# A change to a kernel

A Trainium2 kernel in Tile. Each change is traced through the code before it is run; then its result is given, and at the end why.

## The inputs

From the reference program:

~~~python
D_MODEL = 2048
BATCH = 1
SEQ = 256
DEPTH = 1
CTX_LEN = 256
GRID_W = 64
ATTN_HEADS = 8
ATTN_HEAD_DIM = 64
ATTN_VALUE_DIM = 2 * ATTN_HEAD_DIM
ATTN_WIDTH = ATTN_HEADS * ATTN_VALUE_DIM
QK_WIDTH = 2 * ATTN_HEADS * ATTN_HEAD_DIM
ROPE_THETA = 10000.0
Q_BLOCK = 128
POOL_WINDOWS = (2, 4, 8, 16)
POOL_GROUPS = len(POOL_WINDOWS)
POOL_WIDTH = D_MODEL // 2
POOL_GROUP_DIM = POOL_WIDTH // POOL_GROUPS
N_BRANCHES = 2
D_FF = 4 * D_MODEL
EPS = 1e-6
Q_OFF = 0
K_OFF = Q_OFF + QK_WIDTH
V_OFF = K_OFF + QK_WIDTH
P_OFF = V_OFF + ATTN_WIDTH
G_OFF = P_OFF + POOL_WIDTH
IN_WIDTH = G_OFF + N_BRANCHES * D_MODEL
kernel_name = "hybrid_diffattn_pool_dit_layer"
_drawn_inputs = setup_inputs
def setup_inputs(seed: int = 0) -> dict:
    key = jax.random.key(seed)
    ks = jax.random.split(key, 24)
    f32 = jnp.float32
    def nrm(k, shape, scale):
        return jax.random.normal(k, shape, f32) * scale
    return {
        "x": nrm(ks[0], (BATCH, SEQ, D_MODEL), 1.0),
        "c": nrm(ks[1], (BATCH, D_MODEL), 1.0),
        "ctx": nrm(ks[2], (BATCH, CTX_LEN, D_MODEL), 1.0),
        "c_ctx": nrm(ks[3], (D_MODEL,), 1.0),
        "w_mod": nrm(ks[4], (DEPTH, D_MODEL, 6 * D_MODEL), D_MODEL ** -0.5),
        "b_mod": nrm(ks[5], (DEPTH, 6 * D_MODEL), 0.02),
        "norm_attn_w": 1.0 + nrm(ks[6], (DEPTH, D_MODEL), 0.1),
        "w_in": nrm(ks[7], (DEPTH, D_MODEL, IN_WIDTH), D_MODEL ** -0.5),
        "q_norm_w": 1.0 + nrm(ks[8], (DEPTH, ATTN_HEAD_DIM), 0.1),
        "k_norm_w": 1.0 + nrm(ks[9], (DEPTH, ATTN_HEAD_DIM), 0.1),
        "lambda_q1": nrm(ks[10], (DEPTH, ATTN_HEAD_DIM), 0.1),
        "lambda_k1": nrm(ks[11], (DEPTH, ATTN_HEAD_DIM), 0.1),
        "lambda_q2": nrm(ks[12], (DEPTH, ATTN_HEAD_DIM), 0.1),
        "lambda_k2": nrm(ks[13], (DEPTH, ATTN_HEAD_DIM), 0.1),
        "subln_w": 1.0 + nrm(ks[14], (DEPTH, ATTN_VALUE_DIM), 0.1),
        "pool_w": nrm(ks[15], (DEPTH, POOL_GROUPS, POOL_GROUP_DIM, POOL_GROUP_DIM), POOL_GROUP_DIM ** -0.5),
        "pool_scale": 1.0 + nrm(ks[16], (DEPTH, POOL_WIDTH), 0.1),
        "w_a_up": nrm(ks[17], (DEPTH, ATTN_WIDTH, D_MODEL), ATTN_WIDTH ** -0.5),
        "w_b_up": nrm(ks[18], (DEPTH, POOL_WIDTH, D_MODEL), POOL_WIDTH ** -0.5),
        "w_o": nrm(ks[19], (DEPTH, D_MODEL, D_MODEL), D_MODEL ** -0.5),
        "norm_mlp_w": 1.0 + nrm(ks[20], (DEPTH, D_MODEL), 0.1),
        "w_ff1": nrm(ks[21], (DEPTH, D_MODEL, D_FF), D_MODEL ** -0.5),
        "w_ff2": nrm(ks[22], (DEPTH, D_FF, D_MODEL), D_FF ** -0.5),
    }
def setup_inputs(seed=0):
    import zlib
    import numpy as np
    out = dict(_drawn_inputs(seed))
    spreads = {}
    factors = {'q_norm_w': 4.508,
     'k_norm_w': 3.719,
     'lambda_q1': 200.0,
     'lambda_q2': 158.096,
     'lambda_k2': 8.0}
    for name, (base, spread) in spreads.items():
        noise = np.random.default_rng([zlib.crc32(name.encode()), seed]).standard_normal(out[name].shape)
        drawn = base * np.exp(spread * noise) if base else spread * noise
        out[name] = __import__('jax').numpy.asarray(drawn.astype(out[name].dtype))
    for name, factor in factors.items():
        out[name] = (out[name] * factor).astype(out[name].dtype)
    return out
~~~

## The kernel

This version passes the check below.

~~~python
import math
from functools import partial
from contextlib import ExitStack
import numpy as np
import concourse.bass as bass
import concourse.tile as tile
from concourse import mybir
from concourse._compat import with_exitstack
F32 = mybir.dt.float32
F32R = mybir.dt.float32r
AF = mybir.ActivationFunctionType
ALU = mybir.AluOpType
AX = mybir.AxisListType
P = 128
D = 2048
KT = D // P
T = 256
NH = 8
EPS = 1e-6
LAM0 = 0.8 - 0.6 * math.exp(0.0)
SQ_MAX = 3.39e38
SUM_MAX = 3.385e38
EVERY = 4.4
WINDOWS = (2, 4, 8, 16)
PRM = {}
_o = 0
for _n, _w in (("ident", 128), ("c", 16), ("cc", 16), ("bca", 16), ("bsa", 16), ("nw", 16),
               ("pscale", 8), ("subln", 1), ("edge", 60), ("quads", 2)):
    PRM[_n] = (_o, _o + _w)
    _o += _w
PRM_W = _o
PRQ = {}
_o = 0
for _n, _w in (("cos", 128), ("sin", 128), ("wq", 64), ("wk", 64), ("lq1", 64), ("lk1", 64),
               ("lq2", 64), ("lk2", 64)):
    PRQ[_n] = (_o, _o + _w)
    _o += _w
PRQ_W = _o
@with_exitstack
def layer(ctx: ExitStack, tc, a, out):
    nc = tc.nc
    pool = ctx.enter_context(tc.tile_pool(name="sb", bufs=1))
    psum = ctx.enter_context(tc.tile_pool(name="ps", bufs=8, space=bass.MemoryType.PSUM))
    pe, gp = nc.tensor, nc.gpsimd
    pin = tc.keep_in_program_order
    ordered = [False]
    ordered_pe = [False]
    class Engine:
        def __init__(self, engine, flag):
            self.engine = engine
            self.flag = flag
        def __getattr__(self, name):
            emit = getattr(self.engine, name)
            return (lambda *a, **k: pin(emit(*a, **k))) if self.flag[0] else emit
    act, vec, pe, sp = Engine(nc.scalar, ordered), Engine(nc.vector, ordered), Engine(nc.tensor, ordered_pe), nc.sync
    def bank(name):
        return psum.tile([P, 512], F32, tag="ps", name=name)
    def work(name, shape=None, dt=F32):
        return pool.tile(shape or [P, 512], dt, tag="w2", name=name, bufs=9)
    def s16(name, shape, dt=F32):
        return pool.tile(shape, dt, tag="s16", name=name, bufs=7)
    def s8(name, shape, dt=F32):
        return pool.tile(shape, dt, tag="s8", name=name, bufs=2)
    def small(name, n):
        return pool.tile([P, 16], F32, tag="sm", name=name, bufs=12)[:, 0:n]
    def pairtile(name):
        return s16(name, [P, 2, 8, T], F32R)
    late = [None]
    credit = [0.0]
    credit_rate = [0.0]
    waiting = []
    def later(n, fn):
        waiting.append([n, fn])
    def tick():
        for w in waiting:
            w[0] -= 1
        while waiting:
            due = [w for w in waiting if w[0] <= 0]
            if not due:
                break
            waiting.remove(due[0])
            due[0][1]()
    def flush():
        while waiting:
            waiting.pop(0)[1]()
    def raw_chunk(src, n=1024):
        raw = pool.tile([P, n], F32, tag="raw", name="raw", bufs=5)
        sp.dma_start(raw, src)
        return raw
    def chain(*gens):
        for g in gens:
            yield from g
    stream = []
    def plan(name, *idx, rate=0.0):
        stream.append(((name,) + idx, rate))
    for f in range(KT):
        for i in range(4):
            plan("w_m", f, i)
            if (f, i) == (9, 0):
                plan("prq")
        if f % 2 == 0:
            plan("w_k", 0, f // 2)
            plan("w_q", 0, f // 2)
        if f == 1:
            for i in range(4):
                plan("cT", i)
    for n, g, rate in (("w_v", 0, 1.5), ("w_q", 1, 1.0), ("w_k", 1, 1.5), ("w_v", 1, 1.5)):
        for ch in range(8):
            plan(n, g, ch, rate=rate)
    for g in range(4):
        for i in range(4):
            plan("w_p", 2 * g + i // 2, i % 2, rate=1.0)
            if g > 1 and i == 1:
                plan("pool_w", g - 2)
    for g in range(4):
        for n, nk in (("w_gb_in", 8), ("w_b", 4), ("w_ga_in", 8), ("w_a", 4)):
            for ch in range(nk):
                plan(n, g, ch, rate=0.42)
                if g == 0 and n == "w_gb_in" and ch in (1, 7):
                    plan("pool_w", 2 if ch == 1 else 3)
    for g in range(4):
        for ch in range(8):
            plan("w_o", g, ch, rate=0.25 if g < 3 else 0.0)
            if g == 0:
                plan("x", ch // 4, ch % 4)
    for b in range(9):
        if b == 0:
            for k in range(KT):
                plan("w_ff1a", k, rate=0.25 if k > 3 else 0.0)
        elif b < 8:
            for i in range(16):
                plan("w_ff1", 8 * b - 8 + i // 2, i % 2, rate=0.25)
        for g in range(4 if b > 0 else 0):
            for ch in range(4):
                plan("w_ff2", b - 1, g, ch, rate=0.25)
    AHEAD = 2
    FIRST_AHEAD = 3
    x1s = []
    first = []
    def x1_tile():
        if not x1s:
            x1s.append(s16("x1", [P, 2, D]))
        return x1s[0]
    loaded = []
    done = [0]
    wide = [None]
    def mod_raw(f, i):
        if f % 2 == 0:
            return pool.tile([P, 1024], F32, tag="raw", name="raw", bufs=5)
        if i > 1:
            return pool.tile([P, 1024], F32, tag="aT", name="raw", bufs=2)
        if i == 0:
            wide[0] = s8("raw", [P, 2, 1024])
        return wide[0][:, i, :]
    def load_next():
        key, rate = stream[len(loaded)]
        src = a[key[0]]
        for i in key[1:]:
            src = src[i]
        if key[0] == "prq":
            nc.sync.dma_start(prq, src)
            loaded.append((key, None, None))
            return
        if key[0] in ("cT", "x"):
            dst = cT[:, 4 * key[1]:4 * key[1] + 4, :] if key[0] == "cT" else x1_tile()[:, key[1], key[2] * 512:key[2] * 512 + 512]
            nc.sync.dma_start(dst, src)
            loaded.append((key, None, None))
            return
        n = src.shape[-1]
        if key[0] == "w_m":
            raw = mod_raw(*key[1:])
            sp.dma_start(raw, src)
            loaded.append((key, raw, raw))
            return
        raw = raw_chunk(src, n)
        if key == ("w_ff1a", 0):
            hi, lo = (pool.tile([P, n], F32R, tag="aT", name=nm, bufs=2) for nm in ("hi0", "lo0"))
        elif key == ("w_ff1a", 1):
            halves = [[work(nm, dt=F32R) for nm in ("hi1", "lo1")] for _ in range(2)]
            for h in range(2):
                split(*halves[h], raw[:, h * 512:h * 512 + 512])
            loaded.append((key, *zip(*halves)))
            return
        elif key[:2] == ("w_k", 0):
            if not first:
                first.append(s16("first", [P, 4, 1024], F32R))
            i = 2 * (key[2] % 2)
            hi, lo = first[0][:, i, :], first[0][:, i + 1, :]
        else:
            hi = pool.tile([P, n], F32R, tag="whi", name="whi", bufs=3)
            lo = pool.tile([P, n], F32R, tag="wlo", name="wlo", bufs=3)
        act.copy(hi, raw)
        vec.tensor_sub(lo, raw, hi.bitcast(F32))
        loaded.append((key, hi, lo))
        credit[0] += rate
        credit_rate[0] = rate
        while credit[0] >= 1.0:
            credit[0] -= 1.0
            if late[0] is not None:
                next(late[0], None)
    def wchunk(*key, ahead=AHEAD):
        while len(loaded) < min(done[0] + 1 + ahead, len(stream)) or loaded[done[0]][1] is None:
            if loaded and done[0] < len(loaded) and loaded[done[0]][1] is None:
                done[0] += 1
                continue
            load_next()
        got, hi, lo = loaded[done[0]]
        assert got == key, (got, key)
        loaded[done[0]] = None
        done[0] += 1
        tick()
        return hi, lo
    def split(hi, lo, src):
        act.copy(hi, src)
        vec.tensor_sub(lo, src, hi.bitcast(F32))
    def mm3(o, l_hi, l_lo, r_hi, r_lo, start, stop):
        pe.matmul(o, l_hi, r_hi, start=start, stop=False)
        pe.matmul(o, l_hi, r_lo, start=False, stop=False)
        pe.matmul(o, l_lo, r_hi, start=False, stop=stop)
    def rsq(v, n, div, tag=None):
        mk = (lambda nm: small(nm, n)) if n <= 16 else (lambda nm: work(nm, [P, n]))
        y = mk(tag or "rq_y")
        pin(act.activation(y, v, AF.Ln, scale=div * 2.0 ** -64, bias=epsb))
        act.activation(y, y, AF.Exp, scale=-0.5, bias=ebias)
        t = mk("rq_t")
        vec.scalar_tensor_tensor(t, y, -0.5 * div, y, ALU.mult, ALU.mult)
        vec.scalar_tensor_tensor(t, v, EPS / div, t, ALU.add, ALU.mult)
        vec.scalar_tensor_tensor(y, t, 1.5, y, ALU.add, ALU.mult)
        return y
    prm = pool.tile([P, PRM_W], F32, tag="prm", name="prm")
    prq = s8("prq", [P, PRQ_W])
    nc.sync.dma_start(prm, a["prm"])
    xT = s16("xT", [P, KT, T])
    cT = s16("cT", [P, KT, T])
    for i in range(4):
        nc.sync.dma_start(xT[:, 4 * i:4 * i + 4, :], a["xT"][i])
    def pr(name):
        lo, hi = PRM[name]
        return prm[:, lo:hi]
    def pq(name):
        lo, hi = PRQ[name]
        return prq[:, lo:hi]
    ident = pr("ident")
    ones = pool.tile([P, P], F32R, tag="ones", name="ones")
    vec.memset(ones.bitcast(F32), 1.0)
    ebias = pool.tile([P, 1], F32, tag="ebias", name="ebias")
    vec.memset(ebias, -32.0 * math.log(2.0))
    epsb = pool.tile([P, 1], F32, tag="epsb", name="epsb")
    vec.memset(epsb, EPS * 2.0 ** -64)
    mean = pool.tile([P, P], F32, tag="mean", name="mean")
    vec.memset(mean, 1.0 / P)
    sg = work("sg", [P, 32])
    act.activation(sg, prm[:, PRM["c"][0]:PRM["cc"][1]], AF.Sigmoid)
    tc.keep_in_program_order(act.preload_act_table_set("natural_log_exp_and_others"))
    sil = pool.tile([P, 2, KT], F32, tag="sil", name="sil")
    vec.tensor_mul(sil.rearrange("p a k -> p (a k)"), sg, prm[:, PRM["c"][0]:PRM["cc"][1]])
    cv = work("cv", [P, KT, 32])
    vec.memset(cv, 0.0)
    vec.tensor_copy(cv[:, :, 0:2], sil.rearrange("p a k -> p k a"))
    quads = pr("quads")
    vec.tensor_scalar(pr("bca"), pr("bca"), 1.0, None, ALU.add)
    bias2 = prm[:, PRM["bca"][0]:PRM["bsa"][1]].rearrange("p (a k) -> p a k", a=2)
    tabs = pool.tile([P, 4, 2, 64], F32, tag="tabs", name="tabs")
    wkt = pool.tile([P, 64], F32, tag="wkt", name="wkt")
    nlam = pool.tile([P, 1], F32, tag="nlam", name="nlam")
    sub8 = pool.tile([P, 1], F32, tag="sub8", name="sub8")
    vec.tensor_scalar(sub8, pr("subln"), 1.0 - LAM0, None, ALU.mult)
    def tables():
        vec.tensor_copy(wkt, pq("wk"))
        vec.tensor_scalar(pq("wq"), pq("wq"), 0.125, None, ALU.mult)
        for i, w in enumerate(("wq", "wk")):
            wv = pq(w)
            for t in range(2):
                vec.tensor_mul(tabs[:, 2 * i, t, :], pq("cos")[:, t * 64:t * 64 + 64], wv)
                so = tabs[:, 2 * i + 1, t, :].rearrange("p (a b f) -> p a b f", a=2, b=2)
                si = pq("sin")[:, t * 64:t * 64 + 64].rearrange("p (a b f) -> p a b f", a=2, b=2)
                wr = wv.rearrange("p (a b f) -> p a b f", a=2, b=2)
                for b in range(2):
                    vec.tensor_mul(so[:, :, b, :], si[:, :, b, :], wr[:, :, 1 - b, :])
        lm = work("lm", [P, 2, 64])
        lam2 = small("lam2", 2)
        for i in range(2):
            vec.tensor_mul(lm[:, i, :], pq(f"lq{i + 1}"), pq(f"lk{i + 1}"))
        vec.reduce_sum(lam2, lm, axis=AX.X)
        act.activation(lam2, lam2, AF.Exp)
        vec.tensor_sub(nlam, lam2[:, 1:2], lam2[:, 0:1])
        vec.tensor_scalar(nlam, nlam, -LAM0, None, ALU.add)
    hL = [pairtile(f"hL{i}") for i in range(2)]
    hC = [pairtile(f"hC{i}") for i in range(2)]
    def act_slice(tiles, k, part):
        return tiles[k // 8][:, part, k % 8, :]
    def both(tiles, k):
        return tiles[k // 8][:, :, k % 8, :]
    def tok(tiles, k, part, t):
        return tiles[k // 8][:, part, k % 8, t * P:t * P + P]
    def mod_tile(f, ps):
        raws = [wchunk("w_m", f, i, ahead=FIRST_AHEAD)[0] for i in range(4)]
        c = (f % 2) * T
        for i in range(4):
            for j in range(4):
                k = 4 * i + j
                pe.matmul(ps[32 * j:32 * j + 32, c:c + T], cv[:, k, :], raws[i][:, j * T:j * T + T],
                          start=k < 4, stop=k >= 12)
        rows = work("rows", [P, T])
        act.copy(rows, ps[:, c:c + T])
        return rows
    def mod_columns(f, rows):
        pt = bank("modT")
        for a in range(2):
            pe.matmul(pt[:, 2 * a:2 * a + 2], rows[:, a * P:a * P + P], quads, start=a == 0, stop=a == 1,
                      skip_group_check=True)
        col = small("col", 4)
        act.copy(col, pt[:, 0:4])
        c3 = col.rearrange("p (a c) -> p a c", a=2)
        vec.tensor_add(c3, c3, bias2[:, :, f:f + 1].broadcast_to([P, 2, 2]))
        vec.tensor_scalar(c3[:, 0, :], c3[:, 0, :], pr("nw")[:, f:f + 1], None, ALU.mult)
        return c3
    def hidden(f, t, c3):
        src, h = ((xT, hL), (cT, hC))[t]
        u = work("hw", [P, T])
        ht, k8 = h[f // 8], f % 8
        bias = c3[:, 1, t:t + 1]
        vec.scalar_tensor_tensor(u, src[:, f, :], c3[:, 0, t:t + 1], rms[t], ALU.mult, ALU.mult)
        act.activation(ht[:, 0, k8, :], u, AF.Identity, bias=bias)
        vec.scalar_tensor_tensor(ht[:, 1, k8, :], u, bias, ht[:, 0, k8, :].bitcast(F32), ALU.add, ALU.subtract)
    def tokens(nt):
        return [(hL, 0), (hL, 1), (hC, 0), (hC, 1)][:nt]
    def xmm(banks, toks, k, hi, lo, sl, first, last):
        for ps, (h, t) in zip(banks, toks):
            mm3(ps, tok(h, k, 0, t), tok(h, k, 1, t), hi[:, sl], lo[:, sl], first, last)
    def xstat(w, banks, toks, nk=8, last=1, more=0):
        for ch in range(nk - last + 1):
            n = last if ch == nk - last else 1
            chunks = [wchunk(*w, ch + i, ahead=max(AHEAD - i, more if i == last - 1 else 0)) for i in range(n)]
            order = [(i, kk, t) for i in range(n) for kk in range(2) for t in range(len(banks))]
            if ch == nk - last:
                order.sort(key=lambda o: o[2])
            groups = [order] if n == 1 else [[o for o in order if o[2] == t] for t in range(len(banks))]
            for group in groups:
                for part in range(2):
                    for i, kk, t in group:
                        k = 2 * (ch + i) + kk
                        h, tt = toks[t]
                        wt = chunks[i][part][:, kk * 512:kk * 512 + 512]
                        if part == 0:
                            pe.matmul(banks[t], tok(h, k, 0, tt), wt, start=k == 0, stop=False)
                            pe.matmul(banks[t], tok(h, k, 1, tt), wt, start=False, stop=False)
                        else:
                            pe.matmul(banks[t], tok(h, k, 0, tt), wt, start=False, stop=k == 2 * nk - 1)
            yield len(banks)
    turned = [0, 0]
    def qk_evac(ps, tt, g, dest, tab, wait):
        raw = work("qraw")
        act.copy(raw, ps)
        sq = work("qsq")
        act.activation(sq, ps, AF.Square)
        ss = small("qss", 8)
        vec.reduce_sum(ss, sq.rearrange("p (h d) -> p h d", d=64), axis=AX.X)
        r = rsq(ss, 8, 1.0 / 64)
        r3 = raw.rearrange("p (h d) -> p h d", d=64)
        vec.tensor_mul(r3, r3, r.unsqueeze(2).broadcast_to([P, 8, 64]))
        if tt < 2:
            sq3 = sq.rearrange("p (h d) -> p h d", d=64)
            for ax in range(2):
                for b in range(2):
                    o = ax * 32 + b * 16
                    i = ax * 32 + (1 - b) * 16
                    vec.tensor_mul(sq3[:, :, o:o + 16], r3[:, :, i:i + 16],
                                   tabs[:, tab + 1, tt, o:o + 16].unsqueeze(1).broadcast_to([P, 8, 16]))
            vec.tensor_mul(r3, r3, tabs[:, tab, tt, :].unsqueeze(1).broadcast_to([P, 8, 64]))
            gp.tensor_add(raw, raw, sq)
        else:
            vec.tensor_mul(r3, r3, wkt.unsqueeze(1).broadcast_to([P, 8, 64]))
        def turn():
            pt = bank("qkT")
            for i in range(4):
                pin(pe.transpose(pt[:, i * P:i * P + P], raw[:, i * P:i * P + P], ident))
            act.copy(dest[:, 4 * g:4 * g + 4, tt * P:tt * P + P], pt.rearrange("p (i t) -> p i t", t=P))
            turned[g] += 1
        later(wait, turn)
    def square_sums(src, eng, sb, i):
        sq = [work("sq") for _ in range(2)]
        for h in range(2):
            k = 4 * i + 2 * h
            xs = src[:, k:k + 2, :].rearrange("p a t -> p (a t)")
            act.activation(sq[h], xs, AF.Square)
        eng.tensor_add(sq[0], sq[0], sq[1])
        return lambda: [pin(pe.matmul(sb[:, 0:T], mean, sq[0][:, h * T:h * T + T], start=(i + h == 0), stop=(i + h == 4)))
                        for h in range(2)]
    fb = {}
    held = {}
    def products(n, k):
        w = "w_q" if n == "q" else "w_k"
        if w not in fb:
            fb[w] = [bank(f"{w}_{t}") for t in range(4 if n != "q" else 2)]
        hi, lo = held[w, k // 2]
        c = (k % 2) * 512
        for t in range(2):
            t4 = t + (2 if n == "kc" else 0)
            xmm([fb[w][t4]], [tokens(4)[t4]], k, hi, lo, slice(c, c + 512), k == 0, k == KT - 1)
    cols = {}
    total = []
    def context_squares(i):
        sq = [work("sq") for _ in range(2)]
        for h in range(2):
            act.activation(sq[h], cT[:, 4 * i + 2 * h:4 * i + 2 * h + 2, :].rearrange("p a t -> p (a t)"), AF.Square)
        vec.tensor_add(sq[0], sq[0], sq[1])
        if total:
            vec.tensor_add(total[0], total[0], sq[0])
        else:
            total.append(sq[0])
    def modulate(f, rows):
        cols[f] = mod_columns(f, rows)
        hidden(f, 0, cols[f])
        if f > 2:
            hidden(f, 1, cols[f])
    ordered_pe[0] = True
    sb = bank("ssq")
    for i in range(4):
        square_sums(xT, vec, sb, i)()
    rms = [rsq(sb[:, 0:T], T, P / D, "rms")]
    for f in range(KT):
        if f % 2 == 0:
            ps = bank("mod")
        rows = mod_tile(f, ps)
        if f % 2 == 0:
            for w in ("w_k", "w_q"):
                held[w, f // 2] = wchunk(w, 0, f // 2, ahead=FIRST_AHEAD)
        if f == 0:
            modulate(f, rows)
            products("kx", 0)
            products("q", 0)
        elif f == 1:
            modulate(f, rows)
            products("kx", 1)
            products("q", 1)
        elif f == 2:
            for i in range(4):
                context_squares(i)
            sq = total[0]
            vec.tensor_add(sq[:, 0:T], sq[:, 0:T], sq[:, T:2 * T])
            modulate(f, rows)
            sb = bank("ssq")
            pe.matmul(sb[:, 0:T], mean, sq[:, 0:T], start=True, stop=True)
            rms.append(rsq(sb[:, 0:T], T, P / D, "rms"))
            for k in range(3):
                hidden(k, 1, cols[k])
            products("kc", 0)
            products("kc", 1)
        else:
            products("kx", f - 1)
            modulate(f, rows)
            products("q", f - 1)
            products("kc", f - 1)
        if f == 10:
            tables()
    for n in ("kx", "q", "kc"):
        products(n, KT - 1)
    ordered_pe[0] = False
    kb, qb = fb["w_k"], fb["w_q"]
    qT = s8("qT", [P, NH, T])
    kT = s16("kT", [P, NH, 2 * T])
    for t in range(4):
        qk_evac(kb[t], t, 0, kT, 2, 3 + t)
    for t in range(2):
        qk_evac(qb[t], t, 0, qT, 0, 6 + t)
    ga_bc = s8("ga_bc", [P, D])
    mods = {}
    parts = []
    def late_gen():
        for name in ("ga", "cm", "sm", "gm"):
            if name == "ga":
                dst = ga_bc
            elif name == "gm":
                mods["gm"] = s8("gm_bc", [P, D])
                dst = mods["gm"]
            else:
                if "sb" not in mods:
                    mods["sb"] = s16("sb", [P, 2, D])
                dst = mods["sb"][:, 0 if name == "cm" else 1, :]
            for half in range(2):
                yield
                for part in parts:
                    if part in waiting:
                        waiting.remove(part)
                        part[1]()
                acc = pool.tile([P, 1024], F32, tag="macc", name="macc", bufs=1)
                gp.memset(acc, 0.0)
                nc.gpsimd.dma_start(acc[0:1, :], a["b_" + name][half])
                norm_w = []
                for k in range(KT):
                    raw = raw_chunk(a["w_" + name][half, k])
                    if name == "cm" and k == 8:
                        for q in range(2):
                            norm_w.append(work("nmw"))
                            nc.gpsimd.dma_start(norm_w[q], a["nmw"][2 * half + q])
                    later(2 if credit_rate[0] < 1 else 1, partial(late_part, acc, raw, k))
                    parts.append(waiting[-1])
                    if k == KT - 1:
                        o = dst[:, half * 1024:half * 1024 + 1024]
                        later(2 if credit_rate[0] < 1 else 1, partial(late_split, acc, norm_w, o))
                        parts.append(waiting[-1])
                    yield
    def late_part(acc, raw, k):
        pin(vec.scalar_tensor_tensor(acc, raw, sil[:, 0, k:k + 1], acc, ALU.mult, ALU.add))
    def late_split(acc, norm_w, o):
        for q in range(2):
            part = partial(late_half, q, acc, norm_w, o)
            if q == 0:
                part()
            else:
                later(2, part)
                parts.append(waiting[-1])
    def late_half(q, acc, norm_w, o):
        ah, al = work("ah", dt=F32R), work("al", dt=F32R)
        split(ah, al, acc[:, q * 512:q * 512 + 512])
        later(3, partial(late_sum, ah, al, norm_w[q] if norm_w else None, o[:, q * 512:q * 512 + 512]))
    def late_sum(ah, al, wr, o):
        ps = bank("late")
        pin(pe.matmul(ps, ones, ah, start=True, stop=False))
        pe.matmul(ps, ones, al, start=False, stop=True)
        if wr is not None:
            vec.scalar_tensor_tensor(o, ps, 1.0, wr, ALU.add, ALU.mult)
        else:
            act.copy(o, ps)
    late[0] = late_gen()
    v = s16("v", [P, 4, 1024])
    values = [0]
    def v_group(g):
        bs = [bank(f"v{g}_{t}") for t in range(4)]
        for ch, w in enumerate(xstat(("w_v", g), bs, tokens(4))):
            yield w if g == 0 or ch > 1 else 2 * ch
        for t in range(4):
            act.copy(v[:, t, g * 512:g * 512 + 512], bs[t])
        values[0] += 4
    def k_group(g):
        bs = [bank(f"k{g}_{t}") for t in range(4)]
        for ch, w in enumerate(xstat(("w_k", g), bs, tokens(4))):
            if ch < 7:
                yield w
        for t in range(4):
            qk_evac(bs[t], t, g, kT, 2, 3 + t)
        yield w
    def q_group(g):
        bs = [bank(f"q{g}_{t}") for t in range(2)]
        for _ in xstat(("w_q", g), bs, tokens(2)):
            yield 0
        for t in range(2):
            qk_evac(bs[t], t, g, qT, 0, 4 + t)
    oT = pairtile("oT")
    heads = [0]
    aTs = {}
    ob = {}
    def scores(h, qt):
        pp, mx, sm = [], small("mx", 2), small("sm2", 2)
        bs = []
        for p in range(2):
            ps = bank("sc")
            sl = slice(64 * p, 64 * p + 64)
            pe.matmul(ps, qT[sl, h, qt * P:qt * P + P], kT[sl, h, :], start=True, stop=True)
            vec.reduce_max(mx[:, p:p + 1], ps, axis=AX.X, negate=True)
            bs.append(ps)
        for p in range(2):
            e = work("e")
            act.activation(e, bs[p], AF.Exp, bias=mx[:, p:p + 1], accum_out=sm[:, p:p + 1])
            pp.append(e)
        r = small("rs", 2)
        vec.reciprocal(r, sm)
        vec.tensor_mul(r[:, 1:2], r[:, 1:2], nlam)
        act.activation(pp[1], pp[1], AF.Copy, scale=r[:, 1:2])
        vec.scalar_tensor_tensor(pp[0], pp[0], r[:, 0:1], pp[1], ALU.mult, ALU.add)
        return pp[0]
    def a_transpose(h, qt, at):
        if qt == 0:
            aTs[h] = pool.tile([P, 4, T], F32, tag="aT", name="aT", bufs=2)
        pt = bank("aTp")
        for i in range(4):
            pin(pe.transpose(pt[:, i * P:i * P + P], at[:, i * P:i * P + P], ident))
        act.copy(aTs[h][:, :, qt * P:qt * P + P], pt.rearrange("p (i t) -> p i t", t=P))
    def av(h):
        assert h < values[0]
        if h % 2 == 0:
            ob[h // 2] = bank("ob")
        ps = ob[h // 2]
        for kc in range(4):
            pe.matmul(ps[:, (h % 2) * T:(h % 2) * T + T], v[:, kc, h * P:h * P + P], aTs[h][:, kc, :],
                      start=(kc == 0), stop=(kc == 3))
        if h % 2 == 1:
            osb = work("osb")
            act.copy(osb, ps)
            sq = work("osq")
            act.activation(sq, ps, AF.Square)
            gp.tensor_scalar(sq, sq, SQ_MAX, None, ALU.min)
            def norm():
                sp = bank("osum")
                pin(pe.matmul(sp, mean, sq, start=True, stop=True))
                r = rsq(sp, 512, 1.0)
                vec.scalar_tensor_tensor(r, sp, SUM_MAX / P, r, ALU.is_lt, ALU.mult)
                vec.scalar_tensor_tensor(osb, osb, sub8, r, ALU.mult, ALU.mult)
                o2 = osb.rearrange("p (a t) -> p a t", t=T)
                split(oT[:, 0, h - 1:h + 1, :], oT[:, 1, h - 1:h + 1, :], o2)
                heads[0] += 2
            later(5, norm)
    def attention(h0, h1):
        units = [(h, qt) for h in range(h0, h1) for qt in range(2)]
        behind = []
        for u in units + [None, None]:
            while u and turned[u[0] // 4] < 6 or len(behind) == 2 and behind[0][1] == 1 and values[0] < behind[0][0]:
                yield
            if u:
                behind.append((*u, scores(*u)))
            if len(behind) > 2 or not u:
                h, qt, at = behind.pop(0)
                a_transpose(h, qt, at)
                if qt == 1 and h > h0:
                    av(h - 1)
            yield
        av(h1 - 1)
        yield
    ybh = [None]
    diff = []
    def pooling():
        yb = pairtile("yb")
        ybh[0] = yb
        diff.clear()
        for g, w in enumerate(WINDOWS):
            ps = bank("pin")
            for i in range(2):
                for kc in range(2):
                    hi, lo = wchunk("w_p", 2 * g + i, kc)
                    for kk in range(8):
                        k = 8 * kc + kk
                        sl = slice(kk * P, kk * P + P)
                        mm3(ps[:, i * T:i * T + T], hi[:, sl], lo[:, sl], act_slice(hL, k, 0), act_slice(hL, k, 1),
                            k == 0, k == KT - 1)
                    if g > 1 and i == 0 and kc == 1:
                        pool_out(g - 2)
                    yield 2
            s0 = 8 - w // 2
            sums = []
            for i in range(2):
                src, oth = work("za", [P, T + 16]), work("zb", [P, T + 16])
                gp.memset(src[:, 0:8], 0.0)
                gp.memset(src[:, T + 8:T + 16], 0.0)
                act.copy(src[:, 8:T + 8], ps[:, i * T:i * T + T])
                step, n = 1, T + 16
                while step < w:
                    n -= step
                    gp.tensor_add(oth[:, 0:n], src[:, 0:n], src[:, step:step + n])
                    src, oth = oth, src
                    step *= 2
                sums.append(src[:, s0:s0 + T])
            later(3 if g < 3 else 6, partial(pool_diff, g, w, ps, sums))
    def pool_diff(g, w, ps, sums):
        d = work("d")
        n0, n1 = w // 2, w // 2 - 1
        e0 = PRM["edge"][0] + sum(x - 1 for x in WINDOWS[:g]) * 2
        for i, s in enumerate(sums):
            pin(vec.tensor_mul(s[:, 0:n0], s[:, 0:n0], prm[:, e0:e0 + n0]))
            if n1:
                vec.tensor_mul(s[:, T - n1:T], s[:, T - n1:T], prm[:, e0 + n0:e0 + n0 + n1])
            sl = slice(i * T, i * T + T)
            vec.scalar_tensor_tensor(d[:, sl], s, 1.0 / w, ps[:, sl], ALU.mult, ALU.subtract)
        diff.append((work("dh", dt=F32R), work("dl", dt=F32R)))
        later(1, partial(split, *diff[-1], d))
    def pool_out(g):
        dh, dl = diff[g]
        wh, wl = wchunk("pool_w", g)
        pd = bank("pd")
        for i in range(2):
            for k in range(2):
                sl = slice(k * T + i * P, k * T + i * P + P)
                mm3(pd[:, i * T:i * T + T], wh[:, sl], wl[:, sl], dh[:, k * T:k * T + T],
                    dl[:, k * T:k * T + T], k == 0, k == 1)
        y = work("py", [P, 2, T])
        for i in range(2):
            act.activation(y[:, i, :], pd[:, i * T:i * T + T], AF.Copy, scale=pr("pscale")[:, 2 * g + i:2 * g + i + 1])
        split(ybh[0][:, 0, 2 * g:2 * g + 2, :], ybh[0][:, 1, 2 * g:2 * g + 2, :], y)
    mix = []
    def gates():
        for g in range(4):
            if g % 2 == 0:
                mix.append(pairtile(f"mix{g // 2}"))
            part = []
            for gname, wname in (("w_gb_in", "w_b"), ("w_ga_in", "w_a")):
                pg = [bank(f"pg{t}") for t in range(2)]
                for ch, w in enumerate(xstat((gname, g), pg, tokens(2))):
                    if g == 0 and gname == "w_gb_in" and ch == 1:
                        pool_out(2)
                    yield w
                sgm = [work("sgm") for _ in range(2)]
                for t in range(2):
                    act.activation(sgm[t], pg[t], AF.Sigmoid)
                if g == 0 and gname == "w_gb_in":
                    pool_out(3)
                if wname == "w_a":
                    assert heads[0] == NH
                src = [oT] if wname == "w_a" else [ybh[0]]
                py = [bank(f"pyy{t}") for t in range(2)]
                yield from xstat((wname, g), py, [(src, 0), (src, 1)], nk=4)
                for t in range(2):
                    vec.tensor_mul(sgm[t], sgm[t], py[t])
                part.append(sgm)
            for t in range(2):
                vec.tensor_add(part[0][t], part[0][t], part[1][t])
            later(4, partial(mix_turn, g, part[0]))
    def mix_turn(g, part):
        turn4(mix[g // 2], 4 * (g % 2), part)
    def turn4(m, k8, part):
        for i in range(2):
            pt = bank("turnT")
            for t in range(2):
                for kk in range(2):
                    f = (2 * i + kk) * P
                    pin(pe.transpose(pt[:, kk * T + t * P:kk * T + t * P + P], part[t][:, f:f + P], ident))
            k = k8 + 2 * i
            split(m[:, 0, k:k + 2, :], m[:, 1, k:k + 2, :], pt.rearrange("p (a t) -> p a t", t=T))
    def run(bulk, side, every):
        n = -every
        for w in bulk:
            n += w
            while n >= every:
                n -= every
                next(side, None)
    run(v_group(0), iter(()), 1)
    run(chain(q_group(1), k_group(1), v_group(1), pooling(), gates()), attention(0, 8), EVERY)
    tc.keep_in_program_order(act.preload_act_table_set("natural_log_exp_and_others"))
    x1 = x1_tile()
    ssq = small("ssq8", 8)
    yt = s16("yt", [P, 2, D])
    def scaled(g):
        gs = slice(g * 512, g * 512 + 512)
        for t in range(2):
            vec.tensor_mul(yt[:, t, gs], x1[:, t, gs], mods["sb"][:, 0, gs])
    def projected(g, t, ps):
        gs = slice(g * 512, g * 512 + 512)
        tmp = work("xtmp")
        vec.tensor_mul(tmp, ps, ga_bc[:, gs])
        vec.tensor_add(x1[:, t, gs], tmp, x1[:, t, gs])
        sq = work("x1sq")
        act.activation(sq, x1[:, t, gs], AF.Square, accum_out=ssq[:, 4 * t + g:4 * t + g + 1])
    r2 = {}
    def norm2(t):
        rv = small("rv", 1)
        vec.reduce_sum(rv, ssq[:, 4 * t:4 * t + 4], axis=AX.X)
        r2[t] = rsq(rv, 1, 1.0 / D)
    for g in range(4):
        bs = [bank(f"wo{t}") for t in range(2)]
        for ch, _ in enumerate(xstat(("w_o", g), bs, [(mix, 0), (mix, 1)], last=3 if g == 3 else 1, more=2 if g == 3 else 0)):
            ordered_pe[0] = g == 3 and ch == 4
        if g < 3:
            for t in range(2):
                projected(g, t, bs[t])
            scaled(g)
    while "gm" not in mods:
        next(late[0])
    flush()
    h2 = [pairtile(f"h2_{i}") for i in range(2)]
    def shifted(kp, ts=(0, 1)):
        fs = slice(kp * T, kp * T + T)
        for t in ts:
            vec.scalar_tensor_tensor(yt[:, t, fs], yt[:, t, fs], r2[t], mods["sb"][:, 1, fs], ALU.mult, ALU.add)
    def hidden2(kp, ts=(0, 1)):
        pt = bank("h2T")
        for t in ts:
            for kk in range(2):
                pe.transpose(pt[:, kk * T + t * P:kk * T + t * P + P],
                             yt[:, t, kp * T + kk * P:kp * T + kk * P + P], ident)
        k8 = (2 * kp) % 8
        ht = h2[kp // 4]
        sl = slice(ts[0] * P, ts[-1] * P + P)
        split(ht[:, 0, k8:k8 + 2, sl], ht[:, 1, k8:k8 + 2, sl], pt.rearrange("p (a t) -> p a t", t=T)[:, :, sl])
    acc = s16("acc", [P, 2, D])
    acts = {}
    def ff1_first(wo):
        ordered[0] = True
        bs = [[bank(f"f1_{t}{h}") for h in range(2)] for t in range(2)]
        chunks = {}
        def products(k, t):
            hi, lo = chunks[k]
            for h in range(2):
                whi, wlo = (w[h] if isinstance(w, tuple) else w[:, h * 512:h * 512 + 512] for w in (hi, lo))
                mm3(bs[t][h], tok(h2, k, 0, t), tok(h2, k, 1, t), whi, wlo, k == 0, k == KT - 1)
        projected(3, 0, wo[0])
        norm2(0)
        shifted(0, (0,))
        hidden2(0, (0,))
        chunks[0] = wchunk("w_ff1a", 0, ahead=1)
        products(0, 0)
        projected(3, 1, wo[1])
        shifted(1, (0,))
        hidden2(1, (0,))
        chunks[1] = wchunk("w_ff1a", 1, ahead=1)
        products(1, 0)
        norm2(1)
        shifted(0, (1,))
        chunks[2] = wchunk("w_ff1a", 2, ahead=0)
        products(2, 0)
        hidden2(0, (1,))
        products(0, 1)
        shifted(1, (1,))
        hidden2(1, (1,))
        products(1, 1)
        ordered[0] = ordered_pe[0] = False
        scaled(3)
        shifted(2)
        hidden2(2)
        products(2, 1)
        for k in range(3, KT):
            if k % 2 == 0 and k < 14:
                shifted(k // 2 + 1)
                hidden2(k // 2 + 1)
            chunks[k] = wchunk("w_ff1a", k)
            for t in range(2):
                products(k, t)
        at = pairtile("act")
        acts[0] = at
        for h in range(2):
            part = []
            for t in range(2):
                r = work("relu")
                act.activation(r, bs[t][h], AF.Relu)
                gp.tensor_mul(r, r, r)
                part.append(r)
            later(3 + h, partial(turn4, at, 4 * h, part))
    def ff1(b):
        at = pairtile("act")
        acts[b] = at
        for i in range(4):
            s = work("f1s")
            for j in range(2):
                f = 8 * b - 8 + 2 * i + j
                ps = bank("f1")
                for kc in range(2):
                    hi, lo = wchunk("w_ff1", f, kc)
                    for kk in range(8):
                        k = 8 * kc + kk
                        pe.matmul(ps, hi[:, kk * P:kk * P + P], both(h2, k), start=k == 0, stop=False)
                    for kk in range(8):
                        k = 8 * kc + kk
                        pe.matmul(ps[:, T:2 * T], lo[:, kk * P:kk * P + P], act_slice(h2, k, 0), start=False,
                                  stop=k == KT - 1)
                c = work("f1c", [P, T])
                act.copy(c, ps[:, T:2 * T])
                vec.tensor_add(s[:, j * T:j * T + T], ps[:, 0:T], c)
            sq = work("rsq2")
            r = work("relu")
            act.activation(r, s, AF.Relu)
            gp.tensor_mul(sq, r, r)
            split(at[:, 0, 2 * i:2 * i + 2, :], at[:, 1, 2 * i:2 * i + 2, :], sq.rearrange("p (a t) -> p a t", t=T))
    def ff2(b):
        at = [acts[b]]
        for g in range(4):
            bs = [bank(f"f2_{t}") for t in range(2)]
            for _ in xstat(("w_ff2", b, g), bs, [(at, 0), (at, 1)], nk=4, last=2 if b == 7 and g == 3 else 1):
                pass
            gs = slice(g * 512, g * 512 + 512)
            for t in range(2):
                if b == 0:
                    act.copy(acc[:, t, gs], bs[t])
                elif b < 7:
                    vec.tensor_add(acc[:, t, gs], bs[t], acc[:, t, gs])
                else:
                    n = 256 if g == 3 else 512
                    for c in range(0, 512, n):
                        o = work("o", [P, n])
                        cs = slice(g * 512 + c, g * 512 + c + n)
                        vec.tensor_mul(o, bs[t][:, c:c + n], mods["gm"][:, cs])
                        vec.tensor_add(o, o, acc[:, t, cs])
                        nc.sync.dma_start(out[t * P:t * P + P, cs], o)
    ff1_first(bs)
    for b in range(8):
        if b < 7:
            ff1(b + 1)
        else:
            for g in range(4):
                gs = slice(g * 512, g * 512 + 512)
                for t in range(2):
                    gp.tensor_mul(acc[:, t, gs], acc[:, t, gs], mods["gm"][:, gs])
                    gp.tensor_add(acc[:, t, gs], acc[:, t, gs], x1[:, t, gs])
        ff2(b)
def _xs(w):
    k, n = w.shape
    return w.reshape(k // 256, 2, P, n // 512, 512).transpose(3, 0, 2, 1, 4).reshape(n // 512, k // 256, P, 1024)
def _ws(w):
    k, n = w.shape
    return w.reshape(k // 1024, 8, P, n // P, P).transpose(3, 0, 2, 1, 4).reshape(n // P, k // 1024, P, 1024)
def _ko(w):
    k, n = w.shape
    return w.reshape(k // P, P, n // 1024, 1024).transpose(2, 0, 1, 3)
def _cols(v):
    return v.reshape(-1, P).T
def _layout(inp):
    f = {k: np.asarray(v) for k, v in inp.items()}
    m = {}
    def put(name, arr):
        m[name] = np.ascontiguousarray(arr)
    for n, s in (("xT", "x"), ("cT", "ctx")):
        put(n, f[s][0].T.reshape(4, 4, P, T).transpose(0, 2, 1, 3))
    put("x", f["x"][0].reshape(2, P, 4, 512).transpose(0, 2, 1, 3))
    wm, bm = f["w_mod"][0], f["b_mod"][0]
    chunk = {n: slice(i * D, (i + 1) * D) for i, n in enumerate(("sa", "ca", "ga", "sm", "cm", "gm"))}
    both = np.stack([wm[:, chunk[n]].reshape(4, 4, P, KT, 128) for n in ("ca", "sa")], 4)
    put("w_m", both.transpose(3, 0, 2, 1, 4, 5).reshape(KT, 4, P, 1024))
    for n in ("ga", "cm", "sm", "gm"):
        put("w_" + n, _ko(wm[:, chunk[n]]))
        put("b_" + n, bm[chunk[n]].reshape(2, 1, 1024))
    put("nmw", np.broadcast_to(f["norm_mlp_w"][0].reshape(4, 1, 512), (4, P, 512)))
    wi = f["w_in"][0]
    put("w_q", _xs(wi[:, 0:1024]))
    put("w_k", _xs(wi[:, 1024:2048]))
    put("w_v", _xs(wi[:, 2048:3072]))
    put("w_p", _ws(wi[:, 3072:4096]))
    put("w_ga_in", _xs(wi[:, 4096:6144]))
    put("w_gb_in", _xs(wi[:, 6144:8192]))
    put("pool_w", f["pool_w"][0].reshape(4, 2, P, T).transpose(0, 2, 1, 3).reshape(4, P, 512))
    put("w_a", _xs(f["w_a_up"][0]))
    put("w_b", _xs(f["w_b_up"][0]))
    put("w_o", _xs(f["w_o"][0]))
    put("w_ff1a", _ko(f["w_ff1"][0][:, :1024])[0])
    put("w_ff1", _ws(f["w_ff1"][0][:, 1024:]))
    w2 = f["w_ff2"][0].reshape(8, 1024, D)
    put("w_ff2", np.stack([_xs(w2[b]) for b in range(8)]))
    edge = []
    t = np.arange(T)
    for w in WINDOWS:
        cnt = np.clip(t + w // 2, 0, T) - np.clip(t - w // 2, 0, T)
        e = np.float32(w) / cnt.astype(np.float32)
        ee = np.concatenate([e[:w // 2], e[T - (w // 2 - 1):] if w > 2 else e[:0]])
        edge.append(np.concatenate([ee, np.zeros(2 * (w - 1) - len(ee), np.float32)]))
    edge = np.concatenate(edge)
    pc = {"ident": np.eye(P, dtype=np.float32), "c": _cols(f["c"][0]), "cc": _cols(f["c_ctx"]),
          "bsa": _cols(bm[chunk["sa"]]), "bca": _cols(bm[chunk["ca"]]), "nw": _cols(f["norm_attn_w"][0]),
          "pscale": _cols(f["pool_scale"][0]), "subln": f["subln_w"][0][:, None],
          "edge": np.broadcast_to(edge, (P, len(edge))), "quads": np.tile(np.eye(32, 2, dtype=np.float32), (4, 1))}
    prm = np.zeros((P, PRM_W), np.float32)
    for n, v in pc.items():
        lo = PRM[n][0]
        prm[:, lo:lo + v.shape[1]] = v
    m["prm"] = prm
    inv = (np.float32(10000.0) ** (-np.arange(0, 32, 2, dtype=np.float32) / np.float32(32))).astype(np.float32)
    row = (t // 64).astype(np.float32)[:, None] * inv[None]
    col = (t % 64).astype(np.float32)[:, None] * inv[None]
    cos = np.concatenate([np.cos(row), np.cos(row), np.cos(col), np.cos(col)], 1)
    sin = np.concatenate([-np.sin(row), np.sin(row), -np.sin(col), np.sin(col)], 1)
    pc = {"cos": cos.reshape(2, P, 64).transpose(1, 0, 2).reshape(P, 128),
          "sin": sin.reshape(2, P, 64).transpose(1, 0, 2).reshape(P, 128),
          "wq": f["q_norm_w"], "wk": f["k_norm_w"], "lq1": f["lambda_q1"], "lk1": f["lambda_k1"],
          "lq2": f["lambda_q2"], "lk2": f["lambda_k2"]}
    prq = np.zeros((P, PRQ_W), np.float32)
    for n, v in pc.items():
        lo, hi = PRQ[n]
        prq[:, lo:hi] = np.broadcast_to(v, (P, hi - lo))
    m["prq"] = prq
    return m
def kernel(**inputs):
    import concourse.bacc as bacc
    from concourse.bass_utils import run_bass_kernel_spmd
    arrays = _layout(inputs)
    nc = bacc.Bacc("TRN2", target_bir_lowering=False, num_devices=1)
    aps = {n: nc.dram_tensor(f"in_{n}_dram", v.shape, mybir.dt.from_np(v.dtype), kind="ExternalInput").ap()
           for n, v in arrays.items()}
    out = nc.dram_tensor("out_0_dram", (T, D), F32, kind="ExternalOutput").ap()
    with tile.TileContext(nc) as tc:
        layer(tc, aps, out)
    r = run_bass_kernel_spmd(nc, [{f"in_{n}_dram": v for n, v in arrays.items()}], core_ids=[0])
    return r.results[0]["out_0_dram"].reshape(1, T, D)
~~~

## The check

Each version is built for the chip and then run in the instruction-level simulator with its race detector on. The run must end, and the outputs must be finite and agree with the reference within bounds. A version can fail by a data race, a semaphore race, a deadlock, NaN or inf, wrong values, a read of memory that it has not written, or a refusal by the build. The simulator fills memory that was never written with NaN and refuses most reads of bytes that still belong to an earlier tile. Tile gives a tile its slot at its first write; tiles of one tag take their slots in the order in which the code first writes them, while other ready work may be reordered; a deadlock over slots is found when the kernel is built.

## Change 1, to the kernel above

~~~diff
--- before.py
+++ after.py
@@ -172,7 +172,12 @@
             sp.dma_start(raw, src)
             loaded.append((key, raw, raw))
             return
-        raw = raw_chunk(src, n)
+        if key[:2] in (("w_k", 0), ("w_q", 0)):
+            tag = "whi" if key[0] == "w_k" else "wlo"
+            raw = pool.tile([P, n], F32, tag=tag, name="raw", bufs=3)
+            sp.dma_start(raw, src)
+        else:
+            raw = raw_chunk(src, n)
         if key == ("w_ff1a", 0):
             hi, lo = (pool.tile([P, n], F32R, tag="aT", name=nm, bufs=2) for nm in ("hi0", "lo0"))
         elif key == ("w_ff1a", 1):
@@ -294,7 +299,7 @@
     def tok(tiles, k, part, t):
         return tiles[k // 8][:, part, k % 8, t * P:t * P + P]
     def mod_tile(f, ps):
-        raws = [wchunk("w_m", f, i, ahead=FIRST_AHEAD)[0] for i in range(4)]
+        raws = [wchunk("w_m", f, i, ahead=FIRST_AHEAD + (f == 1))[0] for i in range(4)]
         c = (f % 2) * T
         for i in range(4):
             for j in range(4):
@@ -429,16 +434,16 @@
         if f == 0:
             modulate(f, rows)
             products("kx", 0)
+        elif f == 1:
             products("q", 0)
-        elif f == 1:
             modulate(f, rows)
-            products("kx", 1)
-            products("q", 1)
-        elif f == 2:
             for i in range(4):
                 context_squares(i)
             sq = total[0]
             vec.tensor_add(sq[:, 0:T], sq[:, 0:T], sq[:, T:2 * T])
+            products("kx", 1)
+        elif f == 2:
+            products("q", 1)
             modulate(f, rows)
             sb = bank("ssq")
             pe.matmul(sb[:, 0:T], mean, sq[:, 0:T], start=True, stop=True)
~~~

### Trace

1. The hunks:
- `load_next`: the raw chunks of `("w_k", 0)` and `("w_q", 0)` leave tag `raw` (5 slots) for `whi` and `wlo` (3 each).
- `mod_tile`: `ahead` becomes 4 at f=1.
- First-phase loop: q(0) moves from f=0 to f=1, before `modulate`. The context squares and the fold move from f=2 to f=1. q(1) moves from f=1 to f=2, before `modulate`. Buffers involved: `cT`, tag `w2`, tag `ps`, `held`.

2. Shape and dtype. `_xs` gives [P,1024] chunks, so raw F32 is 4096 bytes, the same as a `whi` or `wlo` F32R tile. Neither tag's slot grows. The DMA writes a plain F32 tile, and the matmul operands are still written by `act.copy(hi, raw)` and `vec.tensor_sub(lo, raw, hi.bitcast(F32))`.

3. First writes in `whi`: rawk0, hiq0, rawk1, hiq1, rawk2, hiq2, and so on. The hi and lo of w_k go to `first`, not to these tags. In `wlo`: rawq0, loq0, rawq1, loq1, and so on. Can these block at 3 slots?
- f=0: two used in each tag.
- f=2: `mod_tile(2)` loads k1 and q1 while hiq0 is live, since q(1) is now later in the code. `whi` holds hiq0, rawk1, hiq1, because rawk0 was released by its split. `wlo` holds loq0, rawq1, loq1, because rawq0 was released once loq0 was written. Exactly three in each.

4. Middle trip, f=4: q(3) comes after `mod_tile(4)`, so hiq1 and loq1 are live. q(1) at f=2 has released hiq0. `whi` holds hiq1, rawk2, hiq2; `wlo` holds loq1, rawq2, loq2. Three each, and none needs a later PE instruction.

5. Last trip, f=15: the look-ahead loads w_v chunks 0, 1 and 2 while hiq7 is live until q(15) after the loop. Chunks 0 and 1 fit, and chunk 2 waits for q(15). Does anything before q(15) need chunk 2? Its consumer is `v_group(0)`, after the loop. ACT and Vector run with `ordered` false, and chunk 2's raw holds one of five `raw` slots with no further `raw` load first. No cycle.

6. Tag `raw` now has only the four w_m tiles of each even f during this phase, so five slots are looser than before.

7. Does `cT` exist when `context_squares` reads it at f=1? Stream indices: w_m f=0 is 0-3, k0 4, q0 5, w_m f=1 6-9, cT 10-13, w_m f=2 14-17, k1 18, q1 19. At (1,3) `done` is 9, so the loop loads until `len(loaded)` is 9+1+4=14: indices 0 through 13. cT3 is issued before the reads in code order. With `FIRST_AHEAD` alone the limit would be 13 and cT3 would be missing; the added term supplies it.

8. Next `wchunk("w_m", 2, 0)`: `done` is 10 with length 14. Entries 10-13 have `None` in field 1 and are skipped. At `done`=14 the first comparison, 14<18, is true and short-circuits before `loaded[14]`. The inner guard `done[0] < len(loaded)` is false, so `load_next` runs.

9. `first` has two halves, by `key[2] % 2`. k2 overwrites half 0, last read by kc(1) at f=2. k2 has index 28, and at (3,3) the limit is 27, so it loads at f=4, after kc(1) in code. The extra look-ahead reaches only cT3.

10. Names: `sq` and `total` are set at f=1 in the body of `layer`; the helpers' `sq` are their own locals. At f=2 the matmul reads the folded `sq[:, 0:T]`. `rms[1]` is appended at f=2 before `hidden(k, 1, ...)`, and `modulate` skips token 1 until f>2.

11. Tag `w2`, 9 slots, at f=1: `cv`, `rms[0]`, rows, u, the running total, and one pair of squares, about seven. Later pairs reuse released slots and depend only on `cT`. The total is held until the `ssq` matmul; rows, u and rsq temporaries at f=2 fit beside it.

12. PSUM, PE in program order: w_k_0 and w_k_1 at f=0, w_q_0 and w_q_1 at f=1. At f=2, four product banks plus `mod`, `modT` and `ssq` make seven. kc adds two after `modT` is copied and released. Maximum eight, with no wait on a later PE instruction. `start` is still k==0 for each product bank, each with its own accumulation group. The order k=0, k=1, k=2 is kept for q.

13. Coverage of q: 0 at f=1, 1 at f=2, f-1 for f≥3, and 15 at the end. All sixteen appear once, with `held["w_q", 0]` serving 0 and 1.

14. Weighing: no fault was found. The riskiest access is the early read of `cT[:, 12:16, :]`, closed by `ahead=FIRST_AHEAD + (f == 1)`. Next is the exactly full `whi`/`wlo`, closed by q(f-1) releasing the older pair before the next even load. Forecast: it should pass.

Verdict before the run: it passes the check (chance of passing: 91 in 100).

### Result

The version passed the check. It also gave the right result on a Trainium2 chip.

## Why change 1 passed

A near version read memory that it had not written, or went out of bounds:

~~~text
RuntimeError: Attempt to read data for sbuf tensor cT_65 (id: 9) accessed memory that's uninitialized
~~~

From that version to this one:

~~~diff
--- before.py
+++ after.py
@@ -300,5 +300,5 @@
         return tiles[k // 8][:, part, k % 8, t * P:t * P + P]
     def mod_tile(f, ps):
-        raws = [wchunk("w_m", f, i, ahead=FIRST_AHEAD)[0] for i in range(4)]
+        raws = [wchunk("w_m", f, i, ahead=FIRST_AHEAD + (f == 1))[0] for i in range(4)]
         c = (f % 2) * T
         for i in range(4):
~~~

The easiest break was reading `cT` before its last quarter had been loaded. The change moves `context_squares(i)` from `f == 2` to `f == 1`. There only the look-ahead of `mod_tile(1, ps)` has issued the `cT` loads.

In `stream`, `w_m` of f=0 takes entries 0 to 3, the first `w_k` and `w_q` take 4 and 5, and `w_m` of f=1 takes 6 to 9. The four `cT` loads are 10 to 13. At the last `wchunk` of f=1, `done[0]` is 9. The bound `done[0] + 1 + ahead` is 13 with `FIRST_AHEAD` alone, so entry 13, which fills `cT[:, 12:16, :]`, is not loaded. With `FIRST_AHEAD + (f == 1)` the bound is 14 and entry 13 is issued before the squares.

The near version differs only in that term, and its message names `cT_65` as uninitialized. The read is most likely the `AF.Square` activation of `context_squares(3)`, since the message names no instruction.

The rule comes from the code's count and the message: Tile orders a read after writes already traced, and a load traced later cannot supply it.

The full `whi` and `wlo` tags also hold: a `w_k` or `w_q` raw is dead once split, so each tag holds at most the older half, the new raw and the new half, three in three slots.

The trace in hindsight. The forecast was right, and step 7 decided it: 9+1+4=14 against 13 without the added term, exactly the near version's failure.

Step 6 is false: "only the four w_m tiles of each even f during this phase". At f=15 the look-ahead bound reaches 88, so `w_v` entries 85, 86 and 87 also take `raw` tiles, as step 5 itself says. Nothing breaks, since three fit in five.

The counts of steps 3, 4, 8 and 9 hold when recounted. Step 11's "about seven" is an estimate. The pass settles that the `whi`/`wlo` slots, the `w2` tiles and the eight PSUM banks of step 12 form no cycle.

To carry over. When a consumer moves earlier in a kernel that issues its loads from a look-ahead stream, compute the highest stream entry loaded at the new point and compare it with the last entry the consumer reads.
